# A change to a kernel

A Trainium2 kernel in raw Bass. Each change is traced through the code before it is run; then its result is given, and at the end why.

## The inputs

From the reference program:

~~~python
D_MODEL = 2048
BATCH = 1
SEQ = 256
DEPTH = 1
RMS_EPS = 1e-6
ROPE_THETA = 10000.0
MIX_WIDTH = D_MODEL
HG_WIDTH = MIX_WIDTH // 2
HG_DK = 128
HG_DV = 128
HG_HEADS = HG_WIDTH // HG_DV
HG_CHUNK = 64
NSA_WIDTH = MIX_WIDTH - HG_WIDTH
NSA_DH = 64
NSA_HEADS = NSA_WIDTH // NSA_DH
NSA_KV = 2
NSA_REP = NSA_HEADS // NSA_KV
CMP_LEN = 32
CMP_STRIDE = 16
CMP_HIDDEN = 256
SEL_LEN = 64
SEL_TOP = 16
WINDOW = 512
Q_BLOCK = 128
MEM_LEN = 256
X_HEADS = 4
X_DH = 128
D_FF = ((8 * D_MODEL // 3) + 255) // 256 * 256
IN_SIZES = (HG_HEADS * HG_DK, HG_HEADS * HG_DK, HG_WIDTH, HG_WIDTH,
            NSA_WIDTH,
            NSA_KV * NSA_DH, NSA_KV * NSA_DH,
            NSA_KV * NSA_DH, NSA_KV * NSA_DH,
            NSA_KV * NSA_DH, NSA_KV * NSA_DH,
            NSA_HEADS * 3)
D_IN = sum(IN_SIZES)
kernel_name = "hybrid_hgrn2_nsa_macaron_layer"
~~~

The reference program's inputs, by name, type and shape:

~~~text
x: float32 [1, 256, 2048]
mem: float32 [1, 256, 2048]
positions: int32 [1, 256]
ffn1_norm: float32 [1, 2048]
ffn1_w_gate: float32 [1, 2048, 5632]
ffn1_w_up: float32 [1, 2048, 5632]
ffn1_w_down: float32 [1, 5632, 2048]
mix_norm: float32 [1, 2048]
w_in: float32 [1, 2048, 5936]
hgrn_lb_logits: float32 [2, 1024]
hgrn_out_norm: float32 [1, 1024]
nsa_cmp_pe: float32 [1, 32, 64]
nsa_cmp_k_w1: float32 [1, 2048, 256]
nsa_cmp_k_w2: float32 [1, 256, 64]
nsa_cmp_v_w1: float32 [1, 2048, 256]
nsa_cmp_v_w2: float32 [1, 256, 64]
w_out: float32 [1, 2048, 2048]
xattn_norm: float32 [1, 2048]
mem_norm: float32 [1, 2048]
xattn_wq: float32 [1, 2048, 512]
xattn_wk: float32 [1, 2048, 512]
xattn_wv: float32 [1, 2048, 512]
xattn_wo: float32 [1, 512, 2048]
ffn2_norm: float32 [1, 2048]
ffn2_w_gate: float32 [1, 2048, 5632]
ffn2_w_up: float32 [1, 2048, 5632]
ffn2_w_down: float32 [1, 5632, 2048]
final_norm: float32 [2048]
~~~

## The kernel

This version passes the check below. Parts that the changes do not touch are left out, as marked.

~~~python
from contextlib import ExitStack
import concourse.bass as bass
from concourse import mybir
P = 128
F32 = mybir.dt.float32
F32R = mybir.dt.float32r
I32 = mybir.dt.int32
U8 = mybir.dt.uint8
ALU = mybir.AluOpType
ACT = mybir.ActivationFunctionType
AX_X = mybir.AxisListType.X
D = 2048
SEQ = 256
NT = SEQ // P
MEM = 256
EPS = 1e-6
D_FF = 5632
HG_HEADS, HG_D = 8, 128
HG_W = HG_HEADS * HG_D
NSA_HEADS, NSA_KV, DH = 16, 2, 64
REP = NSA_HEADS // NSA_KV
CMP_LEN, CMP_STRIDE, CMP_HIDDEN = 32, 16, 256
N_CMP = (SEQ - CMP_LEN) // CMP_STRIDE + 1
CPAD = 16
X_HEADS, X_DH = 4, 128
D_IN = 4 * HG_W + NSA_HEADS * DH + 6 * NSA_KV * DH + NSA_HEADS * 3
C_NSA = 4 * HG_W
C_KV = NSA_HEADS * DH
# ... lines 29 to 37 left out
NW = 512
KT_U = 2
SLOTS = 4
KD = D // P
KF = D_FF // P
U_G = KD // KT_U
U_D = KF // KT_U
FF_CHUNKS = D_FF // NW
D_CHUNKS = D // NW
# ... lines 47 to 52 stand in the diff
CMP = -1
MID = ([(g, j) for g in range(5) for j in range(U_G)] + [(5, j) for j in range(6)]
       + [(CMP, j) for j in range(U_G)] + [(5, j) for j in range(6, U_G)]
# ... lines 56 to 72 left out
U_MEMK = U_OUT + U_G * D_CHUNKS
U_XQ = U_MEMK + U_G
U_MEMV = U_XQ + U_G
# ... lines 76 to 82 stand in the diff
GATE2 = -2
XO_GATE = ((0, 0), (0, 1), (1, 0), (1, 1), (2, 0), (2, 1), (GATE2, 0), (GATE2, 1), (3, 0), (3, 1))
assert len(XO_GATE) == U_XOG * D_CHUNKS + 2
U_DN2 = U_GU2 + 2 * U_G * FF_CHUNKS
U_END = U_DN2 + U_D * D_CHUNKS
B_H1 = 0
# ... lines 89 to 93 left out
B_H2 = B_F2N + 4
# ... lines 95 to 98 left out
LEVELS = [1, 2, 4, 8, 16, 32, 64]
CB = 32
N_IN = 5
def layer_program(nc, a, c, out):
    with ExitStack() as ctx:
        def sem(name):
            return ctx.enter_context(nc.semaphore(name))
        arena = ctx.enter_context(nc.sbuf_tensor("arena", [P, 206 * 1024], U8))
        base = (nc.sbuf_base - 206 * 1024 + 63) // 64 * 64
        at = [base]
        def put(name, shape, dt, size=4):
            n = size
            for s in shape[1:]:
                n *= s
# ... lines 113 to 119 stand in the diff
        xt_end = at[0]
        w_raw_at = at[0]
        w_raw = put("w_raw", [P, SLOTS, KT_U, NW], F32)
        w_hi = put("w_hi", [P, SLOTS, KT_U, NW], F32R)
        w_lo = put("w_lo", [P, SLOTS, KT_U, NW], F32R)
# ... lines 125 to 131 stand in the diff
        mem_x = [nc.alloc_sbuf_tensor_at(f"mem_x{i}", [P, NT, NW], F32, offset=keep + 4096 * i) for i in range(2)]
        memt_raw = [nc.alloc_sbuf_tensor_at(f"memt_raw{i}", [P, 4, MEM], F32, offset=keep + 4096 * i) for i in range(2)]
# ... lines 134 to 146 left out
        var = put("var", [P, 6, NT], F32)
        std = put("std", [P, 6, NT], F32)
# ... lines 149 to 154 stand in the diff
        ffT_lo = put("ffT_lo", [P, KF, SEQ], F32R)
        ff_end = at[0]
# ... lines 157 to 183 left out
        gate = place("gate", [P, NT, NSA_HEADS, 3], o2 + 7680)
# ... lines 185 to 225 left out
        psum = ctx.enter_context(nc.psum_tensor("psum", [P, 8, 512], F32))
        pair = [psum[:, 0:2, :], psum[:, 2:4, :]]
        turn = [psum[:, 4:6, :].rearrange("p b (k t) -> p (b k) t", t=SEQ),
                psum[:, 6:8, :].rearrange("p b (k t) -> p (b k) t", t=SEQ)]
        gate2 = psum[:, 6:8, :]
        hturn = [psum[:, 4 + 2 * b:6 + 2 * b, :].rearrange("p b (k t) -> p (b k) t", t=SEQ) for b in range(2)]
# ... lines 232 to 237 stand in the diff
        turn_lo = sem("turn_lo")
        const_loaded = sem("const_loaded")
# ... lines 240 to 244 left out
        mem_sq = sem("mem_sq")
# ... lines 246 to 249 left out
        xs_lo = sem("xs_lo")
        x_loaded = [sem(f"x_loaded{i}") for i in range(4)]
        sq_done = sem("sq_done")
# ... lines 253 to 260 left out
        gate_ready = sem("gate_ready")
        h_ready = sem("h_ready")
        x_ready = sem("x_ready")
# ... lines 264 to 339 left out
        xo_lo = sem("xo_lo")
# ... lines 341 to 347 left out
        fn_loaded = sem("fn_loaded")
        fn_applied = sem("fn_applied")
        out_scaled = sem("out_scaled")
        out_ready = sem("out_ready")
        stored = sem("stored")
# ... lines 353 to 360 stand in the diff
                if not first:
                    sp.wait_ge(w_lo_ready, u - (SLOTS - 1))
                sp.dma_start(w_raw[:, slot, :, 0:src.shape[2]], src).then_inc(w_loaded[slot], 16)
            def load_mem(i):
                sp.dma_start(mem_x[i % 2][:], a["mem"][:, i * NW:(i + 1) * NW].rearrange("(t p) n -> p t n", p=P))\
                  .then_inc(mem_loaded[i % 2], 16)
            def load_memt(i):
                sp.dma_start(memt_raw[i % 2][:], a["memt"][4 * P * i:4 * P * (i + 1), :].rearrange("(k p) t -> p k t", p=P))\
                  .then_inc(memt_loaded[i % 2], 16)
            def load_xt(j):
# ... lines 371 to 413 stand in the diff
                    sp.dma_start(lvl_f32[:], c["lvl_mask"]).then_inc(mask_loaded, 16)
                src = cols(a["cw1"], j, 0, NW) if g == CMP else cols(a["w_in"], j, *IN_GROUPS[g])
                load(U_IN + i, (U_IN + i) % SLOTS, src)
            for i, (n, j) in enumerate(OUT_ORDER):
                u = U_OUT + i
                if i == OUT_NSA + SLOTS:
                    sp.wait_ge(unit_done, U_OUT + OUT_NSA)
# ... lines 421 to 423 left out
            for u0, w in ((U_MEMK, a["wk"]), (U_XQ, a["wq"]), (U_MEMV, a["wv"])):
                for j in range(U_G):
                    if u0 == U_MEMK and j in (0, 2):
                        sp.wait_ge(memt_lo, j // 2 + 1)
                        load_memt(j // 2 + 2)
# ... lines 429 to 440 stand in the diff
                sp.dma_start(out[rows, 0:C_ACT], x[:, t, 0:C_ACT]).then_inc(stored, 16)
                if t == 0:
                    sp.wait_ge(out_scaled, 1)
                    sp.dma_start(out[rows, C_ACT:D - NW], x[:, t, C_ACT:D - NW]).then_inc(stored, 16)
                sp.wait_ge(out_ready, 2 * t + 2)
                sp.dma_start(out[rows, D - NW:], hb[:, t, :]).then_inc(stored, 16)
            sp.wait_ge(stored, 16 * 6)
        @block.scalar
        def _(act):
            chain = [0]
            def link(ins):
                chain[0] += 1
                ins.then_inc(act_step, 1)
                act.wait_ge(act_step, chain[0])
            def split(u, slot, turn_no, first=False):
                act.wait_ge(w_loaded[slot], 16 * turn_no)
                if not first:
                    act.wait_ge(unit_done, u - (SLOTS - 1))
                nc.scalar.activation(w_hi[:, slot], w_raw[:, slot], ACT.Copy).then_inc(w_hi_ready, 1)
# ... lines 460 to 467 left out
            def take(b, pos, dst, kt, scale=None, junk=None):
                act.wait_ge(turned, b + 1)
                if scale is None:
                    nc.scalar.activation(dst[:, kt:kt + 4, :] if isinstance(kt, int) else dst[:, bass.ts(kt[0], 4), :],
                                         turn[pos], ACT.Copy).then_inc(turn_hi, 1)
                    return
                for j in range(4):
                    last = nc.scalar.activation(dst[:, kt + j, :], turn[pos][:, j, :], ACT.Copy,
                                                scale=vec[:, scale + j:scale + j + 1])
                last.then_inc(turn_hi, 1)
# ... lines 478 to 510 left out
            def mem_squares(n):
                act.wait_ge(mem_loaded[n % 2], 16 * (n // 2 + 1))
                for t in range(NT):
                    last = nc.scalar.activation(sg[:, t, :], mem_x[n % 2][:, t, :], ACT.Square,
                                                accum_out=ss[:, N_MEM, t, n:n + 1])
                last.then_inc(mem_sq, 1)
                act.wait_ge(mem_sq, n + 1)
# ... lines 518 to 520 left out
            for j in range(FIRST):
                for k in range(KT_U):
# ... lines 523 to 526 left out
                    kt, last = KT_U * j + k, k == KT_U - 1
                    nc.scalar.activation(xT_hi[:, kt, :], xt_raw[:, kt, :], ACT.Copy,
                                         scale=vec[:, V_F1 + kt:V_F1 + kt + 1]).then_inc(xs_hi if last else first_hi, 1)
                    if j == 0:
                        act.wait_ge(w_loaded[0] if k else w_first, 16)
                    elif k == 0:
                        act.wait_ge(w_loaded[j], 16)
                    nc.scalar.activation(w_hi[:, j, k, :], w_raw[:, j, k, :], ACT.Copy)\
                      .then_inc(w_hi_ready if last else first_hi, 1)
# ... lines 536 to 559 stand in the diff
                                act.wait_ge(x_loaded[X_SQ.index(k)], 16)
                                squares(x, N_F1, X_SQ.index(k))
# ... lines 562 to 584 stand in the diff
                        step(u0 + U_D * n + k)
                        if k == 4:
                            if n == 0:
                                take(b_h + FF_CHUNKS - 1, 0, ffT_hi, KF - 4)
                            elif b_x is not None:
                                take(b_x + n - 1, 0, xT_hi, 4 * (n - 1), s_x + 4 * (n - 1))
# ... lines 591 to 598 stand in the diff
                                act.wait_ge(lb_exp, 1)
                                nc.scalar.activation(lb_w[:, 2:4, :], lb_w[:, 0:2, :], ACT.Exp).then_inc(lb_exp, 1)
# ... lines 601 to 604 left out
                    if b_x is None and n == D_CHUNKS - 1:
                        nc.scalar.activation(std[:, norm, :], rstd[:, N_F2, :], ACT.Sqrt)
                        for t in range(NT):
                            act.wait_ge(fin_ready, t + 1)
                            nc.scalar.activation(sg[:, t, :], x[:, t, n * NW:(n + 1) * NW], ACT.Square,
                                                 accum_out=ss[:, norm, t, n:n + 1]).then_inc(fin_sq, 1)
                            act.wait_ge(fin_var, t + 1)
                            nc.scalar.activation(std[:, norm, t:t + 1], var[:, norm, t:t + 1], ACT.Sqrt).then_inc(fin_std, 1)
                            act.wait_ge(fin_rstd, t + 1)
                            nc.scalar.activation(x[:, t, C_ACT:D - NW], x[:, t, C_ACT:D - NW], ACT.Copy,
                                                 scale=rstd[:, norm, t:t + 1]).then_inc(out_scaled, 1)
                        return
                    act.wait_ge(x_ready, xr + n + 1)
# ... lines 618 to 844 left out
        def _(dve):
            chain = [0]
            def link(ins):
                chain[0] += 1
                ins.then_inc(dve_step, 1)
                dve.wait_ge(dve_step, chain[0])
            def split(u, slot):
                dve.wait_ge(w_hi_ready, u + 1)
                nc.vector.tensor_tensor(w_lo[:, slot], w_raw[:, slot], w_hi[:, slot].bitcast(F32), ALU.subtract)\
                  .then_inc(w_lo_ready, 1)
# ... lines 855 to 873 left out
            def take(b, pos, lo, klo, hi, khi, scale=None):
                dve.wait_ge(turn_hi, b + 1)
                if scale is None:
                    dyn = not isinstance(klo, int)
                    lo_v = lo[:, bass.ts(klo[0], 4), :] if dyn else lo[:, klo:klo + 4, :]
                    hi_v = hi[:, bass.ts(khi[0], 4), :] if dyn else hi[:, khi:khi + 4, :]
                    nc.vector.tensor_tensor(lo_v, turn[pos], hi_v.bitcast(F32), ALU.subtract).then_inc(turn_lo, 1)
                    return
                for j in range(4):
                    last = nc.vector.scalar_tensor_tensor(
                        out=lo[:, klo + j, :], in0=turn[pos][:, j, :], scalar=vec[:, scale + j:scale + j + 1],
                        in1=hi[:, khi + j, :].bitcast(F32), op0=ALU.mult, op1=ALU.subtract)
                last.then_inc(turn_lo, 1)
# ... lines 887 to 919 left out
            def trig_angles():
# ... lines 921 to 933 left out
                nc.vector.tensor_scalar(a2, a2, TWO_PI / 4, None, ALU.add).then_inc(trig_args, 1)
            nc.vector.memset(warm_up[:], 0.0).then_inc(warm_set, 1)
            nc.vector.memset(std[:, N_F1, :], 0.0).then_inc(warm, 1)
            for j in range(FIRST):
                for k in range(KT_U):
                    kt, last = KT_U * j + k, k == KT_U - 1
# ... lines 940 to 943 left out
                    lo = nc.vector.scalar_tensor_tensor(
                        out=xT_lo[:, kt, :], in0=xt_raw[:, kt, :], scalar=vec[:, V_F1 + kt:V_F1 + kt + 1],
                        in1=xT_hi[:, kt, :].bitcast(F32), op0=ALU.mult, op1=ALU.subtract)
                    if last:
                        lo.then_inc(xs_lo, 1)
# ... lines 949 to 951 left out
                    nc.vector.tensor_tensor(w_lo[:, j, k, :], w_raw[:, j, k, :], w_hi[:, j, k, :].bitcast(F32), ALU.subtract)\
                      .then_inc(w_lo_ready if last else first_lo, 1)
# ... lines 954 to 985 stand in the diff
                    last = nc.vector.scalar_tensor_tensor(out=xc, in0=src[:, t, :], scalar=factor, in1=xc,
                                                          op0=ALU.mult, op1=ALU.add)
                last.then_inc(x_ready, 1)
            def ffn_down(u0, b_h, b_x, s_x):
                for n in range(D_CHUNKS):
# ... lines 991 to 1004 left out
                                lower_bound()
                                trig_angles()
# ... lines 1007 to 1018 stand in the diff
            fill(4)
            take(B_MIXN + 3, 0, xT_lo, 12, xT_hi, 12, V_MIX + 12)
# ... lines 1021 to 1025 left out
            for t in range(NT):
                qv = z_n[:, t, 0:C_KV].rearrange("p (h x d) -> p h x d", x=2, d=DH // 2)
                kv = z_n[:, t, C_KV:C_GATE].rearrange("p (a b g x d) -> p a b g x d", a=3, b=2, g=2, x=2)
                for part in range(4):
                    v, n = (qv, NSA_HEADS) if part == 0 else (kv[:, part - 1, 0], NSA_KV)
                    t1, t2 = v[:, :, 0, :], v[:, :, 1, :]
# ... lines 1032 to 1370 left out
        def _(pe):
            def unit(u, slot, hi, khi, lo, klo, dst, width, first, last, by_tile=False):
                if by_tile:
                    pe.wait_ge(first_lo, u + 1)
                else:
                    pe.wait_ge(w_lo_ready, u + 1)
                for kk in range(KT_U):
                    if by_tile and kk:
                        pe.wait_ge(xs_lo, u + 1)
                        pe.wait_ge(w_lo_ready, u + 1)
                    for t in range(NT):
                        ts = slice(t * P, (t + 1) * P)
                        passes = ((hi[:, khi + kk, ts], w_hi), (hi[:, khi + kk, ts], w_lo), (lo[:, klo + kk, ts], w_hi))
                        for n, (act_t, w) in enumerate(passes):
                            mm = nc.tensor.matmul(dst[:, t, 0:width], act_t, w[:, slot, kk, 0:width],
                                                  start=(first and kk == 0 and n == 0),
                                                  stop=(last and kk == KT_U - 1 and n == 2))
                mm.then_inc(unit_done, 1)
            def half_unit(u, k0, dst, t, last):
                if t == 0:
                    pe.wait_ge(w_lo_ready, u + 1)
                ts = slice(t * P, (t + 1) * P)
                for kk in range(KT_U):
                    passes = ((ffT_hi[:, k0 + kk, ts], w_hi), (ffT_hi[:, k0 + kk, ts], w_lo), (ffT_lo[:, k0 + kk, ts], w_hi))
                    for n, (act_t, w) in enumerate(passes):
                        mm = nc.tensor.matmul(dst[:, t, :], act_t, w[:, u % SLOTS, kk, :], start=False,
                                              stop=(last and kk == KT_U - 1 and n == 2))
                if last:
                    mm.then_inc(fin_done, 1)
            def batch(b, pos, src, wait_taken=True):
                if wait_taken:
                    pe.wait_ge(turn_lo, b)
                for j in range(4):
                    for t in range(NT):
                        tr = nc.tensor.transpose(turn[pos][:, j, t * P:(t + 1) * P], src(j, t), ident[:])
                tr.then_inc(turned, 1)
            def x_tiles(n):
                return lambda j, t: x[:, t, (4 * n + j) * P:(4 * n + j + 1) * P]
# ... lines 1409 to 1445 stand in the diff
                        if n == 0 and k == 0:
                            pe.wait_ge(gate_ready, base_c + FF_CHUNKS)
                        if n == 1 and k == 0:
                            pe.wait_ge(h_ready, base_c + FF_CHUNKS)
                        if n >= 2 and k == 0:
                            pe.wait_ge(x_ready, xr + n - 1)
                        if n == 0 and k == U_D - 2:
                            pe.wait_ge(turn_lo, b_h + FF_CHUNKS)
# ... lines 1454 to 1456 left out
                            continue
                        unit(u, u % SLOTS, ffT_hi, 2 * k, ffT_lo, 2 * k, pair[n % 2], NW, k == 0, k == U_D - 1)
# ... lines 1459 to 1465 stand in the diff
            ffn_up(U_GU1, None, B_H1, None, None, 0)
            ffn_down(U_DN1, B_H1, B_MIXN, 0, 0)
            mid = [0]
            def fill(n):
                for _ in range(n):
# ... lines 1471 to 1473 left out
                    if g == CMP:
                        if j == 0:
                            pe.wait_ge(z_ready, 5)
                        pe.wait_ge(w_lo_ready, u + 1)
                        for kk in range(KT_U):
                            for n_, (tok, w) in enumerate(((blk_hi, w_hi), (blk_hi, w_lo), (blk_lo, w_hi))):
                                mm = nc.tensor.matmul(psum[0:66, 0, :], tok[:, 2 * j + kk, :], w[:, u % SLOTS, kk, :],
                                                      start=(j == 0 and kk == 0 and n_ == 0),
                                                      stop=(j == U_G - 1 and kk == KT_U - 1 and n_ == 2))
                        mm.then_inc(unit_done, 1)
# ... lines 1484 to 1840 left out
def constants():
# ... lines 1842 to 1855 left out
    half = DH // 2
# ... lines 1857 to 1866 left out
def kernel(**inputs):
# ... lines 1868 to 1871 left out
    laid = {
        "x": inputs["x"][0], "mem": inputs["mem"][0], "pos": inputs["positions"][0],
        "xt": inputs["x"][0].T, "memt": inputs["mem"][0].T,
# ... lines 1875 to 1888 stand in the diff
        arrays["in_" + name] = np.ascontiguousarray(value)
        given[name] = nc.dram_tensor("in_" + name, arrays["in_" + name].shape,
                                     mybir.dt.from_np(arrays["in_" + name].dtype), kind="ExternalInput").ap()
    for name, value in constants().items():
        arrays["c_" + name] = value
        tables[name] = nc.dram_tensor("c_" + name, value.shape, mybir.dt.from_np(value.dtype),
                                      kind="ExternalInput").ap()
# ... lines 1896 to 1899 left out
~~~

## The check

Each version is built for the chip and then run in the instruction-level simulator with its race detector on. The run must end, and the outputs must be finite and agree with the reference within bounds. A version can fail by a data race, a semaphore race, a deadlock, NaN or inf, wrong values, a read of memory that it has not written, or a refusal by the build. The simulator fills memory that was never written with NaN and refuses most reads of bytes that still belong to an earlier tile.

## Change 1, to the kernel above

~~~diff
--- before.py
+++ after.py
@@ -47,6 +47,17 @@
 IN_GROUPS = ([(C_NSA + C_KV, NW), (C_NSA + C_KV + NW, D_IN - C_NSA - C_KV - NW),
               (C_NSA, NW), (C_NSA + NW, NW)]
              + [(c, NW) for c in (1024, 1536, 0, 512, 2048, 2560, 3072, 3584)])
+PAIRS = ((0, 1), (2, 3))
+PAIR_AT = (0, 8)
+W_KT = [0] * KD
+for _i, _p in enumerate(PAIR_AT):
+    W_KT[_p], W_KT[_p + 1] = PAIRS[_i]
+_rest = [p for p in range(KD) if p not in PAIR_AT and p - 1 not in PAIR_AT]
+for _kt, _p in enumerate(_rest):
+    W_KT[_p] = 2 * len(PAIRS) + _kt
+U_CH = KD
+MID_EV = PAIR_AT[-1] + 1
+TURN_H = 12
 U_GU1 = 0
 U_DN1 = U_GU1 + 2 * U_G * FF_CHUNKS
 U_IN = U_DN1 + U_D * D_CHUNKS
@@ -76,7 +87,9 @@
 U_XO = U_MEMV + U_G
 U_XOG = X_HEADS // KT_U
 MEMT_AT = (7, 9, 15)
+MEM_SQ = ((0, 14), (0, 15), (1, 10), (1, 11))
 X_AT, X_SQ = (6, 8, 9, 10), (5, 7, 9, 11)
+X_BACK = (13, 15, 17, 19)
 WARM = 16
 FIRST = 2
 U_GU2 = U_XO + U_XOG * D_CHUNKS
@@ -113,7 +126,12 @@
             t = nc.alloc_sbuf_tensor_at(name, shape, dt, offset=at[0])
             at[0] += (n + 31) // 32 * 32
             return t
+        x_at = at[0]
         x = put("x", [P, NT, D], F32)
+        t_f32 = nc.alloc_sbuf_tensor_at("t_f32", [P, 3, NW], F32, offset=x_at)
+        t_lo = nc.alloc_sbuf_tensor_at("t_lo", [P, 3, NW], F32R, offset=x_at)
+        t_hi = nc.alloc_sbuf_tensor_at("t_hi", [P, 3, NW], F32R, offset=x_at + 6144)
+        hid_ff = nc.alloc_sbuf_tensor_at("hid_ff", [P, NT, NW], F32, offset=x_at + 12288)
         at_xT = [at[0]]
         xT_hi = put("xT_hi", [P, KD, SEQ], F32R)
         xT_lo = put("xT_lo", [P, KD, SEQ], F32R)
@@ -125,7 +143,12 @@
         ang_at = at[0]
         sg = put("silu_gate", [P, NT, NW], F32)
         hb = put("ff_hidden", [P, NT, NW], F32)
+        comb = nc.alloc_sbuf_tensor_at("comb", [P, 4, NW], F32, offset=ang_at)
+        s_sum = nc.alloc_sbuf_tensor_at("s_sum", [P, 2, 2, NT, P], F32, offset=ang_at + 4096)
         keep = at[0]
+        s_hi = nc.alloc_sbuf_tensor_at("s_hi", [P, 4, 2, P], F32R, offset=keep)
+        s_f32 = nc.alloc_sbuf_tensor_at("s_f32", [P, 4, 2, P], F32, offset=keep + 4096)
+        s_lo = nc.alloc_sbuf_tensor_at("s_lo", [P, 4, 2, P], F32R, offset=keep + 4096)
         kxT = put("kxT", [P, X_HEADS, MEM], F32)
         vx = put("vx", [P, MEM // P, X_HEADS * X_DH], F32)
         fnorm = nc.alloc_sbuf_tensor_at("final_norm_rows", [P, D], F32, offset=keep)
@@ -149,6 +172,7 @@
         rstd = put("rstd", [P, 6, NT], F32)
         lb_w = put("lb_w", [P, 5, HG_HEADS], F32)
         w2 = put("w2", [P, 2, 2, DH], F32)
+        taken_mark = put("taken_mark", [P, 1], F32)
         at[0] = (at[0] - w_raw_at + 511) // 512 * 512 + w_raw_at
         ff = at[0]
         ffT_hi = put("ffT_hi", [P, KF, SEQ], F32R)
@@ -232,6 +256,18 @@
         w_loaded = [sem(f"w_loaded{i}") for i in range(SLOTS)]
         w_hi_ready = sem("w_hi_ready")
         w_lo_ready = sem("w_lo_ready")
+        t1_ready = sem("t1_ready")
+        t2_ready = sem("t2_ready")
+        t_ready = sem("t_ready")
+        t_hi_ready = sem("t_hi_ready")
+        t_lo_ready = sem("t_lo_ready")
+        s_f32_ready = sem("s_f32_ready")
+        s_hi_ready = sem("s_hi_ready")
+        s_lo_ready = sem("s_lo_ready")
+        p1_copied = sem("p1_copied")
+        combined = sem("combined")
+        c_taken = sem("c_taken")
+        x_saved = sem("x_saved")
         unit_done = sem("unit_done")
         turned = sem("turned")
         turn_hi = sem("turn_hi")
@@ -353,8 +389,9 @@
         block = ctx.enter_context(nc.Block())
         def cols(w, j, c0, width):
             return w[KT_U * P * j:KT_U * P * (j + 1), c0:c0 + width].rearrange("(k p) n -> p k n", p=P)
-        def dyn_cols(w, j, chunk):
-            return w[KT_U * P * j:KT_U * P * (j + 1), bass.ts(chunk, NW)].rearrange("(k p) n -> p k n", p=P)
+        def both(w, kt, chunk):
+            return w[P * kt:P * (kt + 1), bass.ts(chunk, 2 * NW)].rearrange("p (g n) -> p g n", n=NW)
+        x_save = nc.dram_tensor("x_save", (SEQ, D), F32, kind="Internal").ap()
         @block.sync
         def _(sp):
             def load(u, slot, src, first=False):
@@ -371,43 +408,56 @@
                 sp.dma_start(xt_raw[:, KT_U * j:KT_U * j + KT_U, :],
                              a["xt"][KT_U * P * j:KT_U * P * (j + 1), :].rearrange("(k p) t -> p k t", p=P))\
                   .then_inc(xt_loaded[j], 16)
-            def gate_up(u0, wg, wu, k0):
+            def gate_up(u0, w, k0):
                 for k in range(k0, 2 * U_G):
-                    w, j = (wg, wu)[k // U_G], k % U_G
+                    c0, j = k // U_G * NW, k % U_G
                     u = u0 + k
                     if u == 0:
                         for i in range(KT_U):
                             sp.dma_start(xt_raw[:, i, :], a["xt"][P * i:P * (i + 1), :]).then_inc(xt_first[i], 16)
-                            sp.dma_start(w_raw[:, 0, i, :], wg[P * i:P * (i + 1), 0:NW])\
+                            sp.dma_start(w_raw[:, 0, i, :], w[P * i:P * (i + 1), 0:NW])\
                               .then_inc(w_loaded[0] if i else w_first, 16)
                     elif u < U_G:
                         load_xt(u)
                     if u:
-                        load(u, u % SLOTS, cols(w, j, 0, NW), first=u < SLOTS)
+                        load(u, u % SLOTS, cols(w, j, c0, NW), first=u < SLOTS)
                     if not k0 and k in X_AT:
                         n = X_AT.index(k)
                         sp.dma_start(x[:, :, n * NW:(n + 1) * NW],
                                      a["x"][:, n * NW:(n + 1) * NW].rearrange("(t p) n -> p t n", p=P))\
                           .then_inc(x_loaded[n], 16)
                 with sp.Fori(1, FF_CHUNKS) as ch:
-                    for k, w in enumerate((wg, wu)):
-                        for j in range(U_G):
-                            kk = U_G * k + j
-                            load(u0 + 2 * U_G * ch + kk, (u0 + kk) % SLOTS, dyn_cols(w, j, ch))
-            def down(u0, w):
+                    for p in range(U_CH):
+                        load(u0 + U_CH * ch + p, (u0 + p) % SLOTS, both(w, W_KT[p], ch))
+            def down(u0, w, b_h, src):
                 for n in range(D_CHUNKS):
                     for j in range(U_D):
                         u = u0 + U_D * n + j
-                        if u == U_DN1:
+                        if n == 0 and j in X_BACK:
+                            i = X_BACK.index(j)
+                            if i == 0:
+                                sp.wait_ge(unit_done, u0)
+                                sp.wait_ge(turned, b_h + FF_CHUNKS)
+                                if u0 == U_DN2:
+                                    sp.wait_ge(x_saved, 16)
+                            sp.dma_start(x[:, :, i * NW:(i + 1) * NW],
+                                         src[:, i * NW:(i + 1) * NW].rearrange("(t p) n -> p t n", p=P))\
+                              .then_inc(x_loaded[i], 16)
+                        if u == U_DN1 + 10:
+                            sp.wait_ge(unit_done, U_DN1)
                             load_mem(0)
                             load_mem(1)
-                        if u in (U_DN1 + 20, U_DN1 + 21):
-                            sp.wait_ge(mem_sq, u - U_DN1 - 19)
-                            load_mem(u - U_DN1 - 18)
+                        if u in (U_DN1 + 26, U_DN1 + 27):
+                            sp.wait_ge(mem_sq, u - U_DN1 - 25)
+                            load_mem(u - U_DN1 - 24)
+                        if u == U_DN2 + 22:
+                            sp.wait_ge(unit_done, U_DN2)
+                            sp.dma_start(fnorm[:], a["fn"].rearrange("(o n) -> o n", o=1).broadcast_to([P, D]))\
+                              .then_inc(fn_loaded, 16)
                         load(u, u % SLOTS, cols(w, j, n * NW, NW))
             sp.dma_start(vec[:], a["vec"]).then_inc(vec_loaded, 16)
-            gate_up(U_GU1, a["g1"], a["u1"], 0)
-            down(U_DN1, a["d1"])
+            gate_up(U_GU1, a["gu1"], 0)
+            down(U_DN1, a["d1"], B_H1, a["x"])
             for i, (g, j) in enumerate(MID):
                 if i == 2 * U_G:
                     sp.wait_ge(z_ready, 1)
@@ -429,12 +479,9 @@
                     load(u0 + j, (u0 + j) % SLOTS, cols(w, j, 0, NW))
             for i, (n, j) in enumerate(XO_GATE):
                 u = U_XO + i
-                load(u, u % SLOTS, cols(a["g2"], j, 0, NW) if n == GATE2 else cols(a["wo"], j, n * NW, NW))
-            gate_up(U_GU2, a["g2"], a["u2"], 2)
-            sp.wait_ge(xo_lo, 2)
-            sp.dma_start(fnorm[:], a["fn"].rearrange("(o n) -> o n", o=1).broadcast_to([P, D]))\
-              .then_inc(fn_loaded, 16)
-            down(U_DN2, a["d2"])
+                load(u, u % SLOTS, cols(a["gu2"], j, 0, NW) if n == GATE2 else cols(a["wo"], j, n * NW, NW))
+            gate_up(U_GU2, a["gu2"], 2)
+            down(U_DN2, a["d2"], B_H2, x_save)
             for t in range(NT):
                 rows = slice(t * P, (t + 1) * P)
                 sp.wait_ge(out_ready, 2 * t + 1)
@@ -536,24 +583,42 @@
             for j in range(FIRST, SLOTS):
                 split_x(j)
                 split(j, j, 1, first=True)
+            def split_ahead(u0, ch, p, wide, opening=False):
+                u, slot = u0 + U_CH * ch + p + SLOTS, (u0 + p) % SLOTS
+                turn_no = (u0 + p) // SLOTS + 2 + U_CH // SLOTS * ch
+                q = (p + SLOTS) % U_CH
+                i = PAIR_AT.index(q) if q in PAIR_AT else PAIR_AT.index(q - 1) if q - 1 in PAIR_AT else None
+                if not wide or i is None:
+                    split(u, slot, turn_no)
+                    return
+                n_pair = (2 * (FF_CHUNKS - 1) if u0 else 0) + 2 * ch + (-1 if p + SLOTS < U_CH else 1) + i
+                if q in PAIR_AT:
+                    act.wait_ge(t1_ready, n_pair)
+                    split(u, slot, turn_no)
+                    return
+                split(u, slot, turn_no)
+                act.wait_ge(t_ready, n_pair)
+                nc.scalar.activation(t_hi[:], t_f32[:], ACT.Copy).then_inc(t_hi_ready, 1)
             def ffn_up(u0, norm, b_h, b_x3, s_x3, base_c, base_x):
-                def body(ch, first):
-                    for k in range(2 if first and base_c else 0, 2 * U_G):
-                        u = u0 + 2 * U_G * ch + k
-                        if first and k == 4 and b_x3 is not None:
+                base_p = FF_CHUNKS - 1 if u0 else 0
+                def opening():
+                    for k in range(2 if base_c else 0, 2 * U_G):
+                        if k == 4 and b_x3 is not None:
                             take(b_x3, 0, xT_hi, 12, s_x3 + 12)
-                        if first and not base_c and k < U_G - SLOTS:
+                        if not base_c and k < U_G - SLOTS:
                             split_x(SLOTS + k)
-                        split(u + SLOTS, (u0 + k) % SLOTS, (u0 + k) // SLOTS + 2 + (2 * U_G // SLOTS) * ch)
-                        if k == 4 and not first:
-                            take(b_h - 1 + ch, 0, ffT_hi, (ch - 1,))
-                        if first and base_c and k in (2, 3, 5):
+                        split_ahead(u0, 0, k, k + SLOTS >= U_CH, True)
+                        if k == 9:
+                            act.wait_ge(s_f32_ready, 1 + (u0 > 0))
+                            nc.scalar.activation(s_hi[:], s_f32[:], ACT.Copy).then_inc(s_hi_ready, 1)
+                        if base_c and k in (2, 3, 5):
                             n = D_CHUNKS - 1 if k == 5 else k - 1
                             act.wait_ge(x_ready, base_x + n + 1)
                             squares(x, norm, n)
                             if k == 5:
+                                act.dma_start(x_save.rearrange("(t p) n -> p t n", p=P), x[:]).then_inc(x_saved, 16)
                                 root(norm)
-                        if first and not base_c:
+                        if not base_c:
                             if k == 10:
                                 act.dma_start(ident[:], c["ident"]).then_inc(ident_loaded, 16)
                             if k in X_SQ:
@@ -562,23 +627,34 @@
                             if k == 12:
                                 root(norm)
                                 act.wait_ge(rstd_ready, norm + 1)
-                        if k == (U_G - 1 if base_c or not first else U_G + 5):
-                            act.wait_ge(unit_done, u0 + 2 * U_G * ch + U_G)
-                            if first:
-                                if base_c:
-                                    act.wait_ge(h_ready, base_c)
-                            else:
-                                act.wait_ge(h_ready, base_c + ch)
-                            if first and base_c:
+                        if k == (U_G - 1 if base_c else U_G + 5):
+                            act.wait_ge(unit_done, u0 + U_G)
+                            if base_c:
+                                act.wait_ge(h_ready, base_c)
                                 act.wait_ge(rstd_ready, norm + 1)
-                            src = gate2 if first and base_c else pair[0]
+                            src = gate2 if base_c else pair[0]
                             for t in range(NT):
                                 last = nc.scalar.activation(sg[:, t, :], src[:, t, :], ACT.Silu,
                                                             scale=rstd[:, norm, t:t + 1])
                             last.then_inc(gate_ready, 1)
-                body(0, True)
-                with act.Fori(1, FF_CHUNKS) as ch:
+                def body(ch, ending):
+                    for p in range(U_CH):
+                        split_ahead(u0, ch, p, not (ending and p + SLOTS >= U_CH))
+                        if p == MID_EV:
+                            act.wait_ge(unit_done, u0 + U_CH * ch + MID_EV + 1)
+                            act.wait_ge(h_ready, base_c + ch)
+                            nc.scalar.activation(comb[:, 0, :], psum[:, 4, :], ACT.Copy).then_inc(p1_copied, 1)
+                        if p == TURN_H + 1:
+                            take(b_h - 1 + ch, 0, ffT_hi, (ch - 1,))
+                    for t in range(NT):
+                        act.wait_ge(c_taken, 2 * base_c + 2 * ch + t + 1)
+                        last = nc.scalar.activation(comb[:, 2 * t, :], comb[:, 2 * t, :], ACT.Silu,
+                                                    scale=rstd[:, norm, t:t + 1])
+                    last.then_inc(gate_ready, 1)
+                opening()
+                with act.Fori(1, FF_CHUNKS - 1) as ch:
                     body(ch, False)
+                body(FF_CHUNKS - 1, True)
             def ffn_down(u0, norm, b_h, b_x, s_x, xr):
                 for n in range(D_CHUNKS):
                     for k in range(U_D):
@@ -591,8 +667,8 @@
                         if b_x is not None:
                             if n == 1 and k < 8:
                                 load_table(k)
-                            if (n, k) in ((0, 8), (0, 9), (1, 8), (1, 9)):
-                                mem_squares(2 * n + k - 8)
+                            if (n, k) in MEM_SQ:
+                                mem_squares(MEM_SQ.index((n, k)))
                             if (n, k) == (1, 14):
                                 root(N_MEM)
                             if (n, k) == (2, 10):
@@ -954,32 +1030,110 @@
             for j in range(FIRST, SLOTS):
                 split_x(j)
                 split(j, j)
+            def split_ahead(u0, ch, p, wide, opening=False):
+                u, slot = u0 + U_CH * ch + p + SLOTS, (u0 + p) % SLOTS
+                turn_no = (u0 + p) // SLOTS + 2 + U_CH // SLOTS * ch
+                q = (p + SLOTS) % U_CH
+                i = PAIR_AT.index(q) if q in PAIR_AT else PAIR_AT.index(q - 1) if q - 1 in PAIR_AT else None
+                if not wide or i is None:
+                    split(u, slot)
+                    return
+                n_pair = (2 * (FF_CHUNKS - 1) if u0 else 0) + 2 * ch + (-1 if p + SLOTS < U_CH else 1) + i
+                if q not in PAIR_AT:
+                    split(u, slot)
+                    dve.wait_ge(t_hi_ready, n_pair)
+                    nc.vector.tensor_tensor(t_lo[:], t_f32[:], t_hi[:].bitcast(F32), ALU.subtract).then_inc(t_lo_ready, 1)
+                    return
+                next_slot = (slot + 1) % SLOTS
+                b11, b12, b21, b22 = (w_raw[:, x_, g, :] for x_ in (slot, next_slot) for g in range(2))
+                t3, t2, t4 = (t_f32[:, n, :] for n in range(3))
+                if not opening:
+                    dve.wait_ge(unit_done, u0 + U_CH * ch + PAIR_AT[i - 1] + 2)
+                dve.wait_ge(w_loaded[slot], 16 * turn_no)
+                dve.wait_ge(w_loaded[next_slot], 16 * ((u0 + p + 1) // SLOTS + 2 + U_CH // SLOTS * ch))
+                nc.vector.tensor_tensor(t3, b22, b12, ALU.subtract)
+                nc.vector.tensor_tensor(b12, b12, b11, ALU.subtract).then_inc(t1_ready, 1)
+                dve.wait_ge(t1_ready, n_pair)
+                nc.vector.tensor_tensor(t2, b22, b12, ALU.subtract).then_inc(t2_ready, 1)
+                dve.wait_ge(t2_ready, n_pair)
+                nc.vector.tensor_tensor(t4, b21, t2, ALU.subtract).then_inc(t_ready, 1)
+                split(u, slot)
+            def token_forms(nth):
+                if nth == 0:
+                    dve.wait_ge(xs_lo, U_G)
+                x4 = [w[:, PAIRS[0][0]:PAIRS[0][0] + 4, :].bitcast(F32) for w in (xT_hi, xT_lo)]
+                link(nc.vector.tensor_tensor(s_sum[:].rearrange("p i k t s -> p (i k) (t s)"), *x4, ALU.add))
+                a11, a21, a12, a22 = (s_sum[:, :, k, t, :] for k in range(2) for t in range(NT))
+                s1, s2, s3, s4 = (s_f32[:, n] for n in range(4))
+                link(nc.vector.tensor_tensor(s1, a21, a22, ALU.add))
+                nc.vector.tensor_tensor(s3, a11, a21, ALU.subtract)
+                link(nc.vector.tensor_tensor(s2, s1, a11, ALU.subtract))
+                nc.vector.tensor_tensor(s4, a12, s2, ALU.subtract).then_inc(s_f32_ready, 1)
             def ffn_up(u0, norm, b_h, b_x3, s_x3, base_c, sq):
-                def body(ch, first):
-                    for k in range(2 if first and base_c else 0, 2 * U_G):
-                        u = u0 + 2 * U_G * ch + k
-                        if first and k == 4 and b_x3 is not None:
+                nth = 1 if u0 else 0
+                base_e = 3 * (FF_CHUNKS - 1) * nth
+                def products(out, up, gate):
+                    for t in range(NT):
+                        last = nc.vector.scalar_tensor_tensor(
+                            out=out[:, t, :], in0=up(t), scalar=rstd[:, norm, t:t + 1],
+                            in1=gate(t), op0=ALU.mult, op1=ALU.mult)
+                    return last
+                def opening():
+                    for k in range(2 if base_c else 0, 2 * U_G):
+                        if k == 4 and b_x3 is not None:
                             take(b_x3, 0, xT_lo, 12, xT_hi, 12, s_x3 + 12)
-                        if first and not base_c and k < U_G - SLOTS:
+                        if not base_c and k < U_G - SLOTS:
                             split_x(SLOTS + k)
-                        split(u + SLOTS, (u0 + k) % SLOTS)
-                        if first and k == (5 if base_c else 12):
+                        if k == U_CH - SLOTS:
+                            dve.wait_ge(sq_done, sq)
+                            if base_c:
+                                dve.wait_ge(x_saved, 16)
+                        split_ahead(u0, 0, k, k + SLOTS >= U_CH, True)
+                        if k == 8:
+                            token_forms(nth)
+                        if k == 10:
+                            dve.wait_ge(s_hi_ready, nth + 1)
+                            nc.vector.tensor_tensor(s_lo[:], s_f32[:], s_hi[:].bitcast(F32), ALU.subtract)\
+                              .then_inc(s_lo_ready, 1)
+                        if k == (5 if base_c else 12):
                             variance(norm, sq)
                             inverse(norm)
-                        if k == 4 and not first:
+                    dve.wait_ge(unit_done, u0 + U_CH)
+                    dve.wait_ge(gate_ready, base_c + 1)
+                    if b_h:
+                        dve.wait_ge(turned, b_h)
+                    last = products(hid_ff, lambda t: pair[1][:, t, :], lambda t: sg[:, t, :])
+                    last.then_inc(h_ready, 1)
+                    nc.vector.memset(taken_mark[:], 0.0).then_inc(c_taken, 2)
+                def body(ch, ending):
+                    for p in range(U_CH):
+                        split_ahead(u0, ch, p, not (ending and p + SLOTS >= U_CH))
+                        if p == MID_EV:
+                            dve.wait_ge(unit_done, u0 + U_CH * ch + MID_EV + 1)
+                            dve.wait_ge(p1_copied, (FF_CHUNKS - 1) * nth + ch)
+                            nc.vector.tensor_tensor(comb[:, 2, :], psum[:, 5, :], comb[:, 0, :], ALU.add).then_inc(combined, 1)
+                        if p == MID_EV + 1:
+                            dve.wait_ge(combined, base_e + 3 * ch - 2)
+                            nc.vector.tensor_tensor(comb[:, 1:3, :], psum[:, 6:8, :],
+                                                    comb[:, 2, :].unsqueeze(1).broadcast_to([P, 2, NW]), ALU.add)\
+                              .then_inc(combined, 1)
+                        if p == MID_EV + 2:
+                            dve.wait_ge(combined, base_e + 3 * ch - 1)
+                            nc.vector.tensor_tensor(comb[:, 3, :], psum[:, 6, :], comb[:, 2, :], ALU.add).then_inc(combined, 1)
+                        if p == TURN_H + 1:
                             take(b_h - 1 + ch, 0, ffT_lo, (ch - 1,), ffT_hi, (ch - 1,))
-                    dve.wait_ge(unit_done, u + 1)
+                    dve.wait_ge(unit_done, u0 + U_CH * ch + U_CH)
+                    for t in range(NT):
+                        c2 = comb[:, 2 * t:2 * t + 2, :]
+                        nc.vector.tensor_tensor(c2, psum[:, 2 * t:2 * t + 2, :], c2, ALU.add).then_inc(c_taken, 1)
                     dve.wait_ge(gate_ready, base_c + 1 + ch)
-                    if not first or b_h:
-                        dve.wait_ge(turned, b_h + ch)
-                    for t in range(NT):
-                        last = nc.vector.scalar_tensor_tensor(
-                            out=hb[:, t, :], in0=pair[1][:, t, :], scalar=rstd[:, norm, t:t + 1],
-                            in1=sg[:, t, :], op0=ALU.mult, op1=ALU.mult)
+                    dve.wait_ge(turned, b_h + ch)
+                    last = products(hid_ff, lambda t: comb[:, 2 * t + 1, :], lambda t: comb[:, 2 * t, :])
                     last.then_inc(h_ready, 1)
-                body(0, True)
-                with dve.Fori(1, FF_CHUNKS) as ch:
+                opening()
+                with dve.Fori(1, FF_CHUNKS - 1) as ch:
                     body(ch, False)
+                body(FF_CHUNKS - 1, True)
             def residual(src, n, factor):
                 for t in range(NT):
                     xc = x[:, t, n * NW:(n + 1) * NW]
@@ -1007,12 +1161,14 @@
                     if b_x is None and n == D_CHUNKS - 1:
                         dve.wait_ge(sq_done, 20 - 1)
                         dve.wait_ge(fn_loaded, 16)
+                        dve.wait_ge(x_loaded[n], 48)
                         for t in range(NT):
                             nc.vector.tensor_tensor(x[:, t, 0:D - NW], x[:, t, 0:D - NW], fnorm[:, 0:D - NW], ALU.mult)\
                               .then_inc(fn_applied, 1)
                     if b_x is None and n == D_CHUNKS - 1:
                         return
                     dve.wait_ge(unit_done, u0 + U_D * (n + 1))
+                    dve.wait_ge(x_loaded[n], 32 if u0 == U_DN1 else 48)
                     residual(pair[n % 2], n, 0.5)
             ffn_up(U_GU1, N_F1, B_H1, None, None, 0, 4)
             ffn_down(U_DN1, B_H1, B_MIXN, V_MIX)
@@ -1409,37 +1565,85 @@
             pe.wait_ge(warm_set, 1)
             for i in range(WARM):
                 nc.tensor.matmul(turn[1][:, 3, P:SEQ], warm_up[:], warm_up[:], start=True, stop=True)
+            def product(bank, form_hi, form_lo, m_hi, m_lo, first, last):
+                for n, (act_t, w) in enumerate(((form_hi, m_hi), (form_hi, m_lo), (form_lo, m_hi))):
+                    mm = nc.tensor.matmul(psum[:, bank, :], act_t, w, start=(first and n == 0), stop=(last and n == 2))
+                return mm
+            def tokens(kt, t):
+                return xT_hi[:, kt, t * P:(t + 1) * P], xT_lo[:, kt, t * P:(t + 1) * P]
+            def both_unit(u, slot, kt, opens, last):
+                pe.wait_ge(w_lo_ready, u + 1)
+                for t in range(NT):
+                    for g in range(2):
+                        mm = product(2 * t + g, *tokens(kt, t), w_hi[:, slot, g, :], w_lo[:, slot, g, :],
+                                     opens and 2 * t + g == 3, last)
+                mm.then_inc(unit_done, 1)
+            def pair_units(u, slot, i, n_pair, taken):
+                ka, kb = PAIRS[i]
+                nxt = (slot + 1) % SLOTS
+                first, last = i == 0, i == len(PAIRS) - 1
+                def form(n):
+                    return s_hi[:, n, i, :], s_lo[:, n, i, :]
+                def half(sl, g):
+                    return w_hi[:, sl, g, :], w_lo[:, sl, g, :]
+                def made(n):
+                    return t_hi[:, n, :], t_lo[:, n, :]
+                pe.wait_ge(w_lo_ready, u + 1)
+                product(4, *tokens(ka, 0), *half(slot, 0), first, last)
+                product(6, *form(0), *half(slot, 1), first, last)
+                pe.wait_ge(t_lo_ready, n_pair)
+                product(7, *form(2), *made(0), first, last)
+                product(5, *form(1), *made(1), first, last).then_inc(unit_done, 1)
+                pe.wait_ge(w_lo_ready, u + 2)
+                if first:
+                    pe.wait_ge(c_taken, taken - 1)
+                product(0, *tokens(kb, 0), *half(nxt, 0), first, False)
+                product(1, *form(3), *half(nxt, 1), first, False)
+                if first:
+                    pe.wait_ge(c_taken, taken)
+                product(2, *tokens(kb, 1), *made(2), first, False).then_inc(unit_done, 1)
             def ffn_up(u0, b_x, b_h, b_x3, free_b, base_c):
-                def body(ch, first):
-                    for k in range(2 if first and base_c else 0, 2 * U_G):
+                nth = 1 if u0 else 0
+                def opening():
+                    for k in range(2 if base_c else 0, 2 * U_G):
                         g, j = k // U_G, k % U_G
-                        if first and FIRST <= k < U_G and b_x is None:
+                        if FIRST <= k < U_G and b_x is None:
                             pe.wait_ge(xs_lo, j + 1)
-                        if first and g == 0 and j % 2 == 0:
+                        if g == 0 and j % 2 == 0:
                             if b_x is not None:
                                 pe.wait_ge(turn_lo, b_x + j // 2 + 1)
-                        if not first:
-                            if k == 0:
-                                pe.wait_ge(gate_ready, base_c + ch)
-                            if k == U_G:
-                                pe.wait_ge(h_ready, base_c + ch)
-                        elif b_x is not None and k == U_G:
+                        if b_x is not None and k == U_G:
                             pe.wait_ge(*free_b)
                         elif k == 2 * U_G - 1:
                             pe.wait_ge(ident_loaded, 16)
-                        unit(u0 + 2 * U_G * ch + k, (u0 + k) % SLOTS, xT_hi, 2 * j, xT_lo, 2 * j,
-                             gate2 if first and base_c and g == 0 else pair[g], NW, j == 0, j == U_G - 1,
-                             by_tile=first and not base_c and k < FIRST)
-                        if k == 3:
-                            if not first:
-                                pe.wait_ge(h_ready, base_c + ch)
-                                batch(b_h - 1 + ch, 0, lambda j, t: hb[:, t, j * P:(j + 1) * P], False)
-                            elif b_x3 is not None:
-                                pe.wait_ge(x_ready, 12)
-                                batch(b_x3, 0, x_tiles(3))
-                body(0, True)
+                        unit(u0 + k, (u0 + k) % SLOTS, xT_hi, 2 * j, xT_lo, 2 * j,
+                             gate2 if base_c and g == 0 else pair[g], NW, j == 0, j == U_G - 1,
+                             by_tile=not base_c and k < FIRST)
+                        if k == 3 and b_x3 is not None:
+                            pe.wait_ge(x_ready, 12)
+                            batch(b_x3, 0, x_tiles(3))
+                    pe.wait_ge(s_lo_ready, nth + 1)
+                    pe.wait_ge(gate_ready, base_c + 1)
+                    if b_h:
+                        pe.wait_ge(turn_lo, b_h)
+                def body(ch):
+                    for p in range(U_CH):
+                        u, slot = u0 + U_CH * ch + p, (u0 + p) % SLOTS
+                        if p in PAIR_AT:
+                            i = PAIR_AT.index(p)
+                            pair_units(u, slot, i, 2 * (FF_CHUNKS - 1) * nth + 2 * ch - 1 + i, 2 * base_c + 2 * ch)
+                        elif p - 1 not in PAIR_AT:
+                            both_unit(u, slot, W_KT[p], p == PAIR_AT[0] + 2, p == U_CH - 1)
+                        if p == TURN_H:
+                            pe.wait_ge(p1_copied, (FF_CHUNKS - 1) * nth + ch)
+                            pe.wait_ge(combined, 3 * (FF_CHUNKS - 1) * nth + 3 * ch - 2)
+                            pe.wait_ge(h_ready, base_c + ch)
+                            batch(b_h - 1 + ch, 0, lambda j, t: hid_ff[:, t, j * P:(j + 1) * P], False)
+                    pe.wait_ge(combined, 3 * (FF_CHUNKS - 1) * nth + 3 * ch)
+                    pe.wait_ge(turn_lo, b_h + ch)
+                opening()
                 with pe.Fori(1, FF_CHUNKS) as ch:
-                    body(ch, False)
+                    body(ch)
             def ffn_down(u0, b_h, b_x, base_c, xr):
                 for n in range(D_CHUNKS):
                     for k in range(U_D):
@@ -1459,7 +1663,7 @@
                         if k == 3:
                             if n == 0:
                                 pe.wait_ge(h_ready, base_c + FF_CHUNKS)
-                                batch(b_h + FF_CHUNKS - 1, 0, lambda j, t: hb[:, t, j * P:(j + 1) * P])
+                                batch(b_h + FF_CHUNKS - 1, 0, lambda j, t: hid_ff[:, t, j * P:(j + 1) * P])
                             elif b_x is not None:
                                 pe.wait_ge(x_ready, xr + n)
                                 batch(b_x + n - 1, 0, x_tiles(n - 1))
@@ -1875,14 +2079,15 @@
         "vec": np.concatenate([inputs[name].reshape(-1, P) for name in (
             "ffn1_norm", "mix_norm", "xattn_norm", "mem_norm", "ffn2_norm", "hgrn_lb_logits", "nsa_cmp_pe",
             "hgrn_out_norm")]).T,
-        "g1": inputs["ffn1_w_gate"][0], "u1": inputs["ffn1_w_up"][0],
+        "gu1": np.stack([inputs[f"ffn1_w_{w}"][0].reshape(D, FF_CHUNKS, NW) for w in ("gate", "up")], 2).reshape(D, -1),
         "d1": inputs["ffn1_w_down"][0], "w_in": inputs["w_in"][0],
         "cw1": np.concatenate([inputs["nsa_cmp_k_w1"][0], inputs["nsa_cmp_v_w1"][0]], axis=1),
         "kw2": inputs["nsa_cmp_k_w2"][0], "vw2": inputs["nsa_cmp_v_w2"][0],
         "w_out": inputs["w_out"][0],
         "wq": inputs["xattn_wq"][0], "wk": inputs["xattn_wk"][0], "wv": inputs["xattn_wv"][0],
-        "wo": inputs["xattn_wo"][0], "g2": inputs["ffn2_w_gate"][0],
-        "u2": inputs["ffn2_w_up"][0], "d2": inputs["ffn2_w_down"][0], "fn": inputs["final_norm"],
+        "wo": inputs["xattn_wo"][0],
+        "gu2": np.stack([inputs[f"ffn2_w_{w}"][0].reshape(D, FF_CHUNKS, NW) for w in ("gate", "up")], 2).reshape(D, -1),
+        "d2": inputs["ffn2_w_down"][0], "fn": inputs["final_norm"],
     }
     arrays, given, tables = {}, {}, {}
     for name, value in laid.items():
~~~

### Trace

1. The diff in order.
- Constants: `PAIRS`, `PAIR_AT=(0,8)`, `W_KT`, `U_CH=16`, `MID_EV=9`, `TURN_H=12`, `MEM_SQ`, `X_BACK`.
- Overlays: `t_f32`/`t_lo`, `t_hi`, `hid_ff` on `x`; `comb`, `s_sum` on `sg`/`hb`; `s_hi`, `s_f32`/`s_lo` on `keep`. New `taken_mark`.
- Twelve semaphores; DRAM `x_save`.
- SP: merged `gu` weights, x reloads, later `load_mem` and `fnorm`.
- ACT: `split_ahead`, form rounding, `x_save`, bank 4 copy, Silu in `comb`; squares moved to `MEM_SQ`.
- DVE: weight and token forms, combination in `comb`, `c_taken`, products into `hid_ff`, waits on `x_loaded`.
- PE: pair products in banks 4-7 and 0-2, plain products in 0-3, batch from `hid_ff`.
- Host: stacked `gu1`, `gu2`.

2. Space and shapes. `x` is 2*2048*4 = 16384 bytes per partition. `t_f32` takes 0-6143, `t_hi` 6144-12287, `hid_ff` 12288-16383. `comb` is 8192 bytes, exactly `sg` plus `hb`; `s_sum` is 4096, exactly `hb`. Only `taken_mark` grows the arena, by 32 bytes before a 512 rounding. Nothing escapes.

3. Is the algebra right? `a11,a21,a12,a22` are k0t0, k0t1, k1t0, k1t1. S1=a21+a22, S2=S1-a11, S3=a11-a21, S4=a12-S2. T1=b12-b11 in place, t3=b22-b12, t2=b22-T1, t4=b21-t2, the negated T4. Bank 4 holds P1, bank 6 S1*T1, bank 7 S3*t3, bank 5 S2*t2; bank 0 takes a12*b21, bank 1 S4*b22, bank 2 a22*t4. Then comb0=P1, comb2=P1+P6=U2, comb1=U2+P5, comb2=U2+P7=U3, comb3=U3+P5. These are the four Winograd blocks, gate and up for tiles 0 and 1. The second combine reads `comb[:,2]` and writes rows 1 then 2; row 2 is read elementwise before it is replaced. Values agree.

4. Weights. `W_KT` gives tiles 0,1 at positions 0,1, tiles 2,3 at 8,9, the rest 4..15. `both` takes columns 1024*ch, matching `np.stack(..., 2)`; the opening takes columns 0 and 512. Agreement holds.

5. Start flags. Banks 4-7 start at pair 0 and end at pair 1. Banks 0-2 start at pair 0; bank 3 starts at p=2 through `opens and 2 * t + g == 3`. One start per bank per chunk, and the Trainium skill's PSUM page says a start clears bits only in its own bank. Correct.

6. Pair counters. DVE at opening p=12 has q=0, `n_pair`=1; body ch=1, p=4 gives 2; p=12 gives 3. PE asks 2*ch-1+i: 1, 2, 3. The last chunk drops p>=12, so the total is 20, and FFN2 offsets by 20. No mismatch.

7. Are `t` buffers rewritten too early? At p=12 DVE waits `unit_done` for 16ch+10, pair 1 finished; at p=4 it waits 16ch+2. In the opening, `sq_done` and, for FFN2, `x_saved` cover `x`. T1 overwrites `w_raw` before ACT splits, since ACT waits `t1_ready`. Closed.

8. Banks 0-3 between chunks. The opening adds 2 to `c_taken`; ch=1 waits 1 and 2. Body adds one per t; ch=2 waits 3 and 4, ch=10 waits 19 and 20. Totals reach 22 and FFN2 starts at 2*11. Banks 4,5: the p=12 batch waits `p1_copied` and `combined` 3ch-2, the bank 5 read. Banks 6,7 are covered by the end-of-body `combined` 3ch, and 4,5 by `turn_lo`. No bank conflict there.

9. x reload. SP at j=13 waits `unit_done` u0 and `turned` b_h+11, the last `hid_ff` batch at PE n=0, k=3; SP has already issued units 0-12, so no cycle. Counts are 16, 32, 48, and each residual waits 32 or 48. Loads into `keep` wait `unit_done`. `mem_squares` at (0,14) follows the k=4 take, hence the last `hid_ff` write and `comb` reads. Where `trig_angles` fires relative to the moved squares is in left-out lines.

10. `comb` on DVE itself. Does each read follow its writer by a wait? Combine 1 increments `combined` to 3ch-2, and p=10 waits that. Combine 2 gives 3ch-1, and p=11 waits that. Combine 3 writes `comb[:, 3, :]` and gives 3ch. Its DVE reader is c2 at t=1, reading `comb[:, 2:4, :]`. The only new wait in front is `unit_done` u0+16ch+16; no DVE line waits `combined` 3ch.

11. Could another wait cover it? In chunks 1-9, p=12 is wide: DVE writes T1 and waits its own `t1_ready`, incremented after combine 3, so combine 3 is done. In the last chunk, `not (ending and p + SLOTS >= U_CH)` makes p=12..15 plain splits, so that wait is absent. Units 12-15 on PE need `w_lo_ready` from splits at p=8..11, and the p=11 split is issued before combine 3. The p=13 take waits `turn_hi`, which goes back to the batch and only to `combined` 3ch-2 = 28. SP's load of the last slot needs `w_lo_ready` of unit 15, again before combine 3. PE's wait for 30 comes after its last `unit_done`. No chain orders combine 3 before the c2 read in chunk 10.

12. Does DVE queue order suffice? The Trainium skill's VectorE page states that DRAIN does not make a same-engine read-after-write safe and that a compiler treats it as needing a semaphore, though one intervening op hid it in measurement. Four splits and a take lie between, so the value is likely right. The kernel's `link` helper, its own `xs_lo` wait in `token_forms`, and the waits on 3ch-2 and 3ch-1 show self-waits placed for such edges. This edge has none.

13. Weighing. Algebra, counters, banks and reloads close. The open place is combine 3 to c2 in the ending chunk, present on every schedule of both FFNs. The forecast is a data race report on `comb`; if the detector accepts far-apart same-engine order, the version would pass.

Verdict before the run: it fails with a data race (chance of passing: 36 in 100).

### Result

The version failed with a data race.

~~~text
RaceCondition: Single-core race (core 0)
READ(comb_61) without proper synchronization with prior op WRITE(comb_61) which is DVE instruction #383, but this READ is only synchronized with DVE instructions through #382.
Prior Instruction I-3585 : DVE TensorTensor wait:S[combined]>=29 out=[dt.float32@comb_61_set+1536:[[2048, 128], [1, 512]]] in=[dt.float32@psum_set+3072:[[4096, 128], [1, 512]], dt.float32@comb_61_set+1024:[[2048, 128], [1, 512]]] op=AluOpType.add  update:S[combined]++1
Current Instruction I-3598 : DVE TensorTensor out=[dt.float32@comb_61_set+1024:[[2048, 128], [1, 1024]]] in=[dt.float32@psum_set+1024:[[4096, 128], [1, 1024]], dt.float32@comb_61_set+1024:[[2048, 128], [1, 1024]]] op=AluOpType.add  update:S[c_taken]++1
~~~

## Trying a fix

Steps 10 to 12 found it. DVE instruction #383, I-3585 with `combined` >= 29, is combine 3 of chunk 10 in FFN1, writing `comb[:, 3, :]`; I-3598 is c2 at t=1, ordered only through #382. The missing wait is `combined` 3ch = 30.

~~~diff
--- before.py
+++ after.py
@@ -1124,4 +1124,5 @@
                             take(b_h - 1 + ch, 0, ffT_lo, (ch - 1,), ffT_hi, (ch - 1,))
                     dve.wait_ge(unit_done, u0 + U_CH * ch + U_CH)
+                    dve.wait_ge(combined, base_e + 3 * ch)
                     for t in range(NT):
                         c2 = comb[:, 2 * t:2 * t + 2, :]
~~~

The wait asks for combine 3's own increment, already issued by DVE in every chunk: 3ch in FFN1 and 30 + 3ch in FFN2. It cannot deadlock, and the next increment follows it in DVE order. No space or count changes. The remaining risk is a second fault hidden behind this one, in the reloads of `x` or where the moved memory squares share `sg` with the angle code, which is partly left out. Chance of passing: 76 in 100.

The patched version passed the check.

The run confirms that waiting for combine 3's own increment satisfies the check in both FFNs; the patched version was not run on a chip. The patch cures the fault. It also holds `c2` at t = 0, which does not read row 3, and in chunks 1 to 9 it repeats an order already there. A wait placed only before t = 1 would also do. No part of the change is given up.

## Why change 1 failed

The rule that decides the case comes from the message: a read must be synchronized with the write it depends on, even where both run on one engine.

Before the change these lines needed no such wait. The up projection was read straight from `pair[1]` after `unit_done`, and no DVE instruction read a row that an earlier one had combined. The change brought in both the write of row 3 and its later read.

The Trainium skill's VectorE page says one intervening DVE op removed the measured staleness. Six intervene here: four splits, the take and `c2` at t = 0. Harm on a chip is therefore unlikely; that is inferred, since neither version was run on one.

The trace in hindsight. Steps 10 and 11 decided it: the missing wait on `combined` 3ch, and the plain splits of the last chunk, which drop the `t1_ready` wait.

The result settles the doubt in step 13 that the detector might accept far-apart same-engine order. Step 9 left the timing of `trig_angles` to left-out lines; the patched version keeps that code and passed, so the check raised nothing there. No second fault showed.

To carry over. When a loop's last trip is peeled and some work is switched off in it, check each same-engine write and later read in that trip for a wait that the dropped work had supplied by accident.
